# A change to a kernel

A Trainium2 kernel in Tile. Each change is traced through the code before it is run; then its result is given, and at the end why.

## The inputs

From the reference program:

~~~python
D_MODEL = 1024
BATCH = 1
SEQ = 512
DEPTH = 2
CTX_LEN = 256
GRID_W = 64
HEAD_DIM = 64
FOURIER_W = 256
FOURIER_GROUPS = 4
ATTN_HEADS = 6
ATTN_KV_HEADS = 2
ATTN_GROUP = ATTN_HEADS // ATTN_KV_HEADS
ATTN_W = ATTN_HEADS * HEAD_DIM
KV_W = ATTN_KV_HEADS * HEAD_DIM
RWKV_HEADS = 6
RWKV_W = RWKV_HEADS * HEAD_DIM
MIX_W = FOURIER_W + ATTN_W + RWKV_W
WINDOW = 128
BLOCK = 128
ROPE_BASE = 10000.0
DECAY_LORA = 64
ICLR_LORA = 64
GATE_LORA = 128
CONV_W = 3
FFN_DIM = 2752
N_MOD = 9
NORM_EPS = 1e-6
GN_EPS = 64e-5
IN_WIDTHS = (FOURIER_W, ATTN_W, KV_W, KV_W, RWKV_W, RWKV_W, RWKV_W, DECAY_LORA, DECAY_LORA, ICLR_LORA, ICLR_LORA, GATE_LORA)
IN_W = FOURIER_W + ATTN_W + 2 * KV_W + 3 * RWKV_W + 2 * DECAY_LORA + 2 * ICLR_LORA + GATE_LORA
kernel_name = 'hybrid_fourier_swa_rwkv7_prefix_dit'
_drawn_inputs = setup_inputs
def setup_inputs(seed: int = 0) -> dict:
    key = jax.random.key(seed)
    ks = jax.random.split(key, 32)
    L, D, F = DEPTH, D_MODEL, FFN_DIM
    f32 = jnp.float32
    def nrm(i, shape, scale):
        return jax.random.normal(ks[i], shape, f32) * scale
    return {
        'x': nrm(0, (BATCH, SEQ, D), 1.0),
        'c': nrm(1, (BATCH, D), 1.0),
        'ctx': nrm(2, (BATCH, CTX_LEN, D), 1.0),
        'c_ctx': nrm(3, (D,), 1.0),
        'mod_w': nrm(4, (L, D, N_MOD * D), 0.5 * D ** -0.5),
        'mod_b': nrm(5, (L, N_MOD * D), 0.02),
        'norm_g': 1.0 + nrm(6, (L, 6, D), 0.05),
        'ffn1_wi': nrm(7, (L, D, 2 * F), D ** -0.5),
        'ffn1_wo': nrm(8, (L, F, D), F ** -0.5),
        'mix_w_in': nrm(9, (L, D, IN_W), D ** -0.5),
        'mix_w_out': nrm(10, (L, MIX_W, D), MIX_W ** -0.5),
        'attn_sink': nrm(11, (L, ATTN_HEADS), 0.5),
        'rwkv_conv': nrm(12, (L, CONV_W, 3 * RWKV_W), 0.2).at[:, CONV_W // 2].add(1.0),
        'rwkv_w0': jax.random.uniform(ks[13], (L, 2, RWKV_W), f32, -6.0, 1.0),
        'rwkv_w2': nrm(14, (L, 2, DECAY_LORA, RWKV_W), 0.1),
        'rwkv_a0': nrm(15, (L, 2, RWKV_W), 0.5),
        'rwkv_a2': nrm(16, (L, 2, ICLR_LORA, RWKV_W), 0.5 * ICLR_LORA ** -0.5),
        'rwkv_g2': nrm(17, (L, GATE_LORA, RWKV_W), GATE_LORA ** -0.5),
        'rwkv_k_k': 0.85 + nrm(18, (L, RWKV_W), 0.05),
        'rwkv_k_a': 1.0 + nrm(19, (L, RWKV_W), 0.05),
        'rwkv_r_k': nrm(20, (L, RWKV_HEADS, HEAD_DIM), 0.1),
        'rwkv_ln_g': 1.0 + nrm(21, (L, RWKV_W), 0.05),
        'rwkv_ln_b': nrm(22, (L, RWKV_W), 0.02),
        'ffn2_wi': nrm(23, (L, D, 2 * F), D ** -0.5),
        'ffn2_wo': nrm(24, (L, F, D), F ** -0.5),
    }
def setup_inputs(seed=0):
    import zlib
    import numpy as np
    out = dict(_drawn_inputs(seed))
    spreads = {}
    factors = {'attn_sink': 64.0,
     'rwkv_w2': 4.426,
     'rwkv_k_k': 15.117,
     'rwkv_k_a': 3.852,
     'rwkv_ln_g': 13.609,
     'rwkv_ln_b': 33.991}
    for name, (base, spread) in spreads.items():
        noise = np.random.default_rng([zlib.crc32(name.encode()), seed]).standard_normal(out[name].shape)
        drawn = base * np.exp(spread * noise) if base else spread * noise
        out[name] = jnp.asarray(drawn.astype(out[name].dtype))
    for name, factor in factors.items():
        out[name] = (out[name] * factor).astype(out[name].dtype)
    return out
~~~

## The kernel

This version passes the check below. Parts that the changes do not touch are left out, as marked.

~~~python
from contextlib import ExitStack
import numpy as np
import concourse.bass as bass
import concourse.tile as tile
from concourse import mybir
F32 = mybir.dt.float32
F32R = mybir.dt.float32r
BF = mybir.dt.bfloat16
AF = mybir.ActivationFunctionType
OP = mybir.AluOpType
AX = mybir.AxisListType
PS = bass.MemoryType.PSUM
DR = bass.MemoryType.DRAM
D, S, CL, DEPTH, FFN = 1024, 512, 256, 2, 2752
NT = S + CL
FT = [(i, min(128, FFN - i)) for i in range(0, FFN, 128)]
LAT = [("l", i) for i in range(4)]
CTX = [("c", i) for i in range(2)]
def r32(ap):
    return ap.bitcast(F32)
TOTAL = {True: 250.0, False: 215.0}
class Net:
    def __init__(self, ctx, tc, a, out):
        self.ctx, self.tc, self.nc, self.a, self.out = ctx, tc, tc.nc, a, out
        nc = self.nc
        P = lambda n, **k: ctx.enter_context(self.pool(n, **k))
# ... lines 27 to 29 left out
        self.dp = P("dram", bufs=1, space=DR)
        self.dma = nc.sync.dma_start
        cp = self.cp
        self.ident = self.const("ident", [128, 128])
        self.eps = cp.tile([128, 1], F32, name="eps")
# ... lines 35 to 40 left out
        self.hT = None
        self.late = []
    marks = None
    def mark(self, label):
        if self.marks is not None:
            self.marks.append((label, self.nc.next_id()))
    def pool(self, name, bufs=1, **k):
        if k.get("space") != DR:
            k["reuse_waits"] = "tile"
        return self.tc.tile_pool(name=name, bufs=bufs, **k)
    def const(self, name, shape, key=None):
        t = self.cp.tile(shape, F32, name=name)
        self.dma(t, self.a[key or name])
        return t
    def layer_params(self, l):
        nc, a = self.nc, self.a
        st = self.xp.tile([128, 128], F32, name="prow", tag="prow", bufs=2)
# ... lines 58 to 64 left out
        ps = self.pst.tile([128, 512], F32, name="pm", tag="m")
        nc.tensor.transpose(ps[:, :128], st, self.ident)
        pc = self.cp.tile([128, 96], F32, name=f"pcol", bufs=2)
        nc.vector.tensor_copy(pc, ps[:, :96])
        return pc
    def cond(self):
        nc = self.nc
        rows = self.xp.tile([16, 128], F32, name="crow", tag="prow", bufs=2)
        self.dma(rows[0:8], self.a["c"][0].rearrange("(k p) -> k p", p=128))
        self.dma(rows[8:16], self.a["c_ctx"].rearrange("(k p) -> k p", p=128))
        sl = self.xp.tile([16, 128], F32, name="crow2", tag="prow", bufs=2)
        nc.scalar.activation(sl, rows, AF.Silu)
        ps = self.pst.tile([128, 512], F32, name="pm", tag="m")
        nc.tensor.transpose(ps[:, :16], sl, self.ident[:16, :16])
        cT = self.cp.tile([128, 16], F32, name="cT")
        nc.vector.tensor_copy(cT, ps[:, :16])
        self.cT = cT
        self.cTz = self.cp.tile([128, 8, 32], F32, name="cTz")
# ... lines 83 to 87 left out
    def behind(self, inst):
        if self.anchor is not None:
            self.tc.add_manual_dep(inst.ins, self.anchor.ins.name, mybir.DependencyInfo(
                mybir.DependencyClass.NoSync, mybir.DependencyReason.DATA), reason="spread over the recurrence")
    def mod_tiles(self, l):
        if l not in self.md:
            self.md[l] = [self.dp.tile([2, D], F32, name=f"md{l}_{m}") for m in range(9)]
            self.mcol[l] = self.cp.tile([128, 2, 9, 8], F32, name="mcol", bufs=2)
    def mod_steps(self, l, m, wp, pf):
# ... lines 97 to 99 left out
        for h in range(2):
            cs = slice(m * D + h * 512, m * D + (h + 1) * 512)
            st = {}
            def part(q, cs=cs, st=st):
                self.mark('mod')
                w = wp.tile([128, 4, 512], F32, name="wmod", bufs=2)
                self.dma(w, self.a["mod_w"][l, q * 512:(q + 1) * 512, cs].rearrange("(k p) c -> p k c", p=128))
                if q == 0:
                    st["ps"] = pf([128, 512])
                for g in range(4):
                    r = slice(32 * g, 32 * g + 32)
                    self.behind(nc.tensor.matmul(st["ps"][r], lhsT=self.cTz[:, 4 * q + g], rhs=w[:, g], start=(q == 0), stop=(q == 1),
                                     tile_position=(0, 32 * g)))
            def total(h=h, cs=cs, st=st):
                self.mark('modt')
                acc = wp.tile([128, 512], F32, name="macc", bufs=1)
# ... lines 116 to 128 left out
    def mod(self, l, ms, stg):
        nc = self.nc
        self.mod_tiles(l)
        ps = self.pst.tile([128, 512], F32, name="pmod", tag="m")
# ... lines 133 to 138 left out
        for kt in range(8):
            ts = []
            for m in ms:
                t = stg.tile([128, D], F32, name="stg", tag="stg")
# ... lines 143 to 155 left out
        pt = self.pst.tile([128, 4, 128], F32, name="pmT", tag="m")
# ... lines 157 to 162 left out
    def norm_cols(self, l, n, m_shift, m_scale):
        nc = self.nc
        pc, mc = self.pcol[l], self.mcol[l]
        A = self.sp.tile([128, 2, 8], F32, name="acol", tag="acol", bufs=2)
        g = pc[:, n * 8:(n + 1) * 8]
        for s in range(2):
            nc.vector.scalar_tensor_tensor(A[:, s], mc[:, s, m_scale], 1.0, g, op0=OP.add, op1=OP.mult)
        return {"l": (A[:, 0], mc[:, 0, m_shift]), "c": (A[:, 1], mc[:, 1, m_shift])}
    def gate_row(self, l, n, m, s, half):
        nc = self.nc
        t = self.xp.tile([128, D], F32, name="grow" + s, tag="grow" + s, bufs=1)
        src = self.md[l][m][(0 if s == "l" else 1), :]
        self.dma(t, bass.AP(tensor=src.tensor, offset=src.offset, ap=[[0, 128], [1, D]]))
        gb = self.rows("gb")
        src = self.a["norm_g"][l, n]
        self.dma(gb, bass.AP(tensor=src.tensor, offset=src.offset, ap=[[0, 128], [1, D]]))
        nc.vector.scalar_tensor_tensor(t, t, half, gb, op0=OP.mult, op1=OP.mult)
        return t
    def rows(self, name="xn"):
        return self.xp.tile([128, D], F32, name=name, tag="xn", bufs=4)
    def rstd(self, x, junk):
        nc = self.nc
        ss = self.sp.tile([128, 1], F32, name="ss")
        nc.scalar.activation(junk, x, AF.Square, accum_out=ss)
        sd = self.sp.tile([128, 1], F32, name="sd")
        nc.scalar.activation(sd, ss, AF.Sqrt, bias=self.eps, scale=1.0 / D)
        rs = self.sp.tile([128, 1], F32, name="rs")
        nc.vector.reciprocal(rs, sd)
        return rs
    def new_h(self):
        self.hT = {}
        for s, n in (("l", S), ("c", CL)):
            for p in ("h", "o"):
                self.hT[s, p] = self.hp.tile([128, 8, n], F32R, name=f"h{s}{p}", tag=f"h{s}{p}")
        self.xn = {}
    def prenorm(self, t, x, cols, xn):
        nc = self.nc
        s, i = t
        rs = self.rstd(x, xn)
        nc.vector.tensor_scalar(xn, x, rs, None, op0=OP.mult)
        self.xn[t] = xn
        if i % 2 == 0:
            return
        self.late.append([2, lambda: self.spread(s, i, cols[s])])
    def flush(self, rest=True):
        for e in self.late:
            e[0] -= 1
        while self.late and (rest or self.late[0][0] == 0):
            self.late.pop(0)[1]()
    def spread(self, s, i, cols):
        nc = self.nc
        A, B = cols
        pair = [self.xn[s, i - 1], self.xn[s, i]]
        n0 = (i - 1) * 128
        for k2 in range(4):
            ps = self.pst.tile([128, 2, 256], F32, name="ptr", tag="a")
            f = self.xp.tile([128, 2, 256], F32, name="hf", tag="hf", bufs=2)
            for k in range(2):
                kt = 2 * k2 + k
                for j in range(2):
                    nc.tensor.transpose(ps[:, k, j * 128:(j + 1) * 128], pair[j][:, kt * 128:(kt + 1) * 128], self.ident)
                nc.scalar.activation(f[:, k], ps[:, k], AF.Identity, bias=B[:, kt:kt + 1], scale=A[:, kt:kt + 1])
            hi, lo = (self.hT[s, p][:, 2 * k2:2 * k2 + 2, n0:n0 + 256] for p in "ho")
            (nc.gpsimd if k2 % 2 else nc.vector).tensor_copy(hi, f)
            nc.vector.tensor_sub(lo, f, r32(hi))
    def load_x(self, t):
        x = self.xp.tile([128, D], F32, name="xt", tag="xt")
        self.dma(x, self.xsrc[t])
        return x
    def start_norm(self, toks, cols):
        self.new_h()
        for t in toks:
            self.prenorm(t, self.load_x(t), cols, self.rows())
            self.flush()
    def residual(self, t, o, grow, xn):
        nc = self.nc
        rs = self.rstd(o, xn)
        x = self.load_x(t)
        nc.vector.scalar_tensor_tensor(o, o, rs, grow, op0=OP.mult, op1=OP.mult)
        nc.vector.tensor_add(x, x, o)
        return x
    def keep_x(self, t, x, name):
        d = self.dp.tile([128, D], F32, name=f"{name}_{t[0]}{t[1]}")
        self.dma(d, x)
        self.xsrc[t] = d
    def split_w(self, srcs, shape):
        nc = self.nc
        t, h, o = (self.rp.tile(shape, dt, name=n, tag=n, bufs=self.ring[n != "stg"])
                   for n, dt in (("stg", F32), ("wh", F32R), ("wo", F32R)))
        i = 0
        for src in srcs:
            if len(shape) == 2:
                self.dma(t[i:i + src.shape[0]], src)
                i += src.shape[0]
            else:
                self.dma(t[:, :, i:i + src.shape[-1]], src)
                i += src.shape[-1]
        nc.scalar.copy(h, t)
        nc.vector.tensor_sub(o, t, r32(h))
        return h, o
    def prod(self, ps, w, s, c0, n):
        j = 0
        for kt in range(8):
            for wp, hp in ((0, "h"), (0, "o"), (1, "h")):
                self.nc.tensor.matmul(ps[:, :n], lhsT=w[wp][:, kt], rhs=self.hT[s, hp][:, kt, c0:c0 + n],
                                      start=(j == 0), stop=(j == 23))
                j += 1
    def ffn(self, l, wi, wo, toks, post, mods=()):
        self.mark('ffn')
        nc, tc = self.nc, self.tc
        ctxs = any(s == "c" for s, _ in toks)
        wi = wi[l].rearrange("(k p) c -> p k c", p=128)
        wo = wo[l]
        mods = list(mods)
        with self.pool("ffn", bufs=1) as fp, self.pool("ring", side="right") as rp:
            self.rp, self.ring = rp, (3, 6)
            acc = {t: fp.tile([128, D], F32, name=f"acc{t[0]}{t[1]}") for t in toks}
            hT = self.hT
            tiles = FT[-1:] + FT[:-1]
            chunks = [tiles[:2]] + [tiles[i:i + 5] for i in range(2, len(tiles), 5)]
            for ci, ch in enumerate(chunks):
                g, units = [], []
                for c0, w in ch:
                    if w == 64:
                        ws = [self.split_w([wi[:, :, c0:c0 + w], wi[:, :, FFN + c0:FFN + c0 + w]], [128, 8, 128])]
                    else:
                        ws = [self.split_w([wi[:, :, c:c + w]], [128, 8, w]) for c in (c0, FFN + c0)]
                    units.append((w, ws))
                def gated(sg, cs, w, pg, pu):
                    if w == 64:
                        r = slice(64, 128)
                        nc.scalar.activation(sg[r, cs], pg[0:64], AF.Silu)
                        nc.vector.tensor_mul(sg[r, cs], sg[r, cs], pg[r])
                    else:
                        nc.scalar.activation(sg[:, cs], pg, AF.Silu)
                        nc.vector.tensor_mul(sg[:, cs], sg[:, cs], pu)
                parts = [("c", 0, CL)] if ctxs else []
                parts += [("l", 0, 256), ("l", 256, 256)] if ci == 0 else [("l", 0, S)]
                n = NT if ctxs else S
                sgs = [acc[t][:, :NT] for t in toks[-2:]] if ci == 0 else [None] * len(units)
                lat = {}
                for group in ([units] if ci == 0 else [[u] for u in units]):
                    for s, c0, m in (parts if ci == 0 else parts[::-1]):
                        for ui, (w, ws) in enumerate(units):
                            if (w, ws) not in group:
                                continue
                            if sgs[ui] is None:
                                sgs[ui] = fp.tile([128, NT], F32, name="sg", bufs=1)
                            sg = sgs[ui]
                            if s == "c":
                                pc = self.pst.tile([128, 2, CL], F32, name="pc", tag="m" if ci == 0 and ui else "c")
                                ps = [pc[:, j] for j in range(2)]
                            else:
                                if ui not in lat:
                                    lat[ui] = [self.pst.tile([128, 512], F32, name="pg", tag="a") for _ in ws]
# ... lines 318 to 322 left out
                for sg, (w, ws) in zip(sgs, units):
                    gh = fp.tile([128, NT], F32R, name="gh", bufs=5)
# ... lines 325 to 330 left out
                    else:
                        go = fp.tile([128, NT], F32R, name="go", bufs=5)
# ... lines 333 to 344 left out
                for t in toks:
                    t0 = t[1] * 128 + (S if t[0] == "c" else 0)
                    for hf in range(2):
                        cs = slice(hf * 512, hf * 512 + 512)
                        ps = self.pst.tile([128, 512], F32, name="po", tag="b")
                        for n, (x, y, r) in enumerate(todo):
                            nc.tensor.matmul(ps, lhsT=x[r, t0:t0 + 128], rhs=y[r, cs], start=(n == 0), stop=(n == len(todo) - 1))
                        if ci == 0:
                            nc.scalar.copy(acc[t][:, cs], ps)
                        else:
                            nc.vector.tensor_add(acc[t][:, cs], acc[t][:, cs], ps)
                    if ci == len(chunks) - 1:
                        self.flush(False)
                        post(t, acc[t])
            self.flush()
    def mixer(self, l, need_ctx):
        nc, tc, a = self.nc, self.tc, self.a
        self.l = l
        self.need_ctx = need_ctx
        win = a["mix_w_in"][l].rearrange("(k p) c -> p k c", p=128)
        hT = self.hT
        with self.pool("mixo", bufs=1) as mo:
            self.mo = mo
            self.sink = mo.tile([128, 2, 6], F32, name="sink")
# ... lines 369 to 371 left out
            w2t = [mo.tile([102, 384], F32, name=f"w2t{z}") for z in range(2)]
# ... lines 373 to 377 left out
            a2t = mo.tile([128, 384], F32, name="a2t")
            self.dma(a2t, a["rwkv_a2"][l].rearrange("z r c -> (z r) c"))
            g2t = mo.tile([128, 384], F32, name="g2t")
            self.dma(g2t, a["rwkv_g2"][l])
            oka = mo.tile([128, 3], F32, name="oka")
            pc = self.pcol[l]
            nc.vector.tensor_scalar(oka, pc[:, 84:87], -0.5, 1.0, op0=OP.mult, op1=OP.add)
            sel = mo.tile([128, 3, 6], F32, name="sel")
            self.dma(sel, a["sel"])
            self.zgd = self.dp.tile([128, NT], F32, name=f"zgd{l}")
            self.mixd = self.dp.tile([128, 8, NT], F32, name=f"mixd{l}")
            self.part = [self.dp.tile([128, D], F32, name=f"part{l}_{i}") for i in range(6)]
            self.rw = dict(w2t=w2t, a2t=a2t, g2t=g2t, oka=oka, sel=sel)
            bones = mo.tile([128, 128], F32, name="bones")
            self.dma(bones, a["bones"])
            self.rkd = self.dp.tile([128, 6, NT], F32, name=f"rkd{l}")
            self.bvd = self.dp.tile([128, 3, NT], F32, name=f"bvd{l}")
            self.vtd = self.dp.tile([2, 64, 12, 3, 64], F32, name=f"vtd{l}")
            self.qd = self.dp.tile([128, 3, NT], F32, name=f"qd{l}")
            self.twd = self.dp.tile([2, 102, NT], F32, name=f"twd{l}")
            self.zad = self.dp.tile([128, NT], F32, name=f"zad{l}")
            wm = mo.tile([128, 2, 128], F32, name="wm")
            self.dma(wm, a["wmask"])
            kf = mo.tile([128, NT], F32, name="kf")
            vt = mo.tile([128, 6, 128], F32, name="vt")
            self.att = (wm, kf, vt)
            with self.pool("ring", side="right") as rp, self.pool("psi", bufs=1, space=PS) as pi:
                self.rp, self.ring = rp, (3, 3)
                self.at = lambda shape, name="at": pi.tile(shape, F32, name=name, tag="at", bufs=5)
                def load(c0):
                    return self.split_w([win[:, :, c:c + w] for c, w in (c0 if isinstance(c0, list) else [(c0, 128)])], [128, 8, 128])
                def proj(c0, ctxs=True, w=None, pcx=None):
                    w = w or load(c0)
                    pl = pi.tile([128, 512], F32, name="pil", tag="pil", bufs=2)
                    for c in (0, 256) if pcx is not None else (0,):
                        self.prod(pl[:, c:], w, "l", c, 256 if pcx is not None else S)
                    if ctxs and pcx is None:
                        pcx = pi.tile([128, 512], F32, name="pic", tag="pic", bufs=1)
                        self.prod(pcx, w, "c", 0, CL)
                    return pl, pcx[:, :CL] if ctxs else None
                self.mark('inp')
                for z in range(2):
                    t = rp.tile([102, 384], F32, name="selT", bufs=1)
                    self.dma(t[96:102], a["selT"])
                    nc.gpsimd.tensor_mul(w2t[z][96:102], w2t[z][96:102], t[96:102])
                tw = [rp.tile([(102, 65)[z], NT], F32, name=f"tw{z}", bufs=1) for z in range(2)]
                def unit_keys():
                    parts = ((0, 512), (512, 256))
                    ss = [self.at([128, 512]) for _ in parts]
                    for p in range(3):
                        sq = rp.tile([128, NT], F32, name="sqk", tag="t3", bufs=2)
                        nc.scalar.activation(sq, ck[p], AF.Square, scale=pc[:, 81 + p:82 + p])
                        for q, (c0, w) in zip(ss, parts):
                            nc.tensor.matmul(q[96:102, :w], lhsT=sel[:, p], rhs=sq[:, c0:c0 + w], start=(p == 0), stop=(p == 2))
                    rk = tw[0][96:102]
                    for q, (c0, w) in zip(ss, parts):
                        nc.vector.tensor_scalar(rk[:, c0:c0 + w], q[96:102, :w], 1e-24, None, op0=OP.max)
                    nc.scalar.activation(rk, rk, AF.Sqrt)
                    nc.vector.reciprocal(rk, rk)
                    self.dma(self.twd[0, 96:102], rk)
                def conv(i, cv, ctxs, **first):
                    pl, pcx = proj(896 + 128 * i, ctxs=ctxs, **first)
                    w = [pc[:, 48 + 9 * j + i:49 + 9 * j + i] for j in range(3)]
                    for ps, c in ((pl, cv[:, :S]), (pcx, cv[:, S:])):
                        if ps is None:
                            continue
                        nc.scalar.mul(c, ps, w[1])
                        nc.vector.scalar_tensor_tensor(c[:, 1:], ps[:, :-1], w[0], c[:, 1:], op0=OP.mult, op1=OP.add)
                        nc.vector.scalar_tensor_tensor(c[:, :-1], ps[:, 1:], w[2], c[:, :-1], op0=OP.mult, op1=OP.add)
                    return cv
                n = NT if need_ctx else S
                ck, first = [], []
                for p in range(3):
                    w = load(896 + 128 * (3 + p))
                    first.append(dict(w=w, pcx=self.at([128, 512])))
                    self.prod(first[-1]["pcx"], w, "c", 0, CL)
                for p in range(3):
                    ck.append(conv(3 + p, rp.tile([128, NT], F32, name=f"ck{p}", bufs=1), True, **first[p]))
                    self.dma(self.rkd[:, 3 + p], ck[p])
                unit_keys()
                self.fourier(l, proj, need_ctx)
                self.mark('inp')
                pl, pcx = proj(2048)
                for z in range(2):
                    nc.scalar.activation(tw[z][0:64, :S], pl[z * 64:(z + 1) * 64], AF.Tanh)
                    nc.scalar.activation(tw[z][0:64, S:], pcx[z * 64:(z + 1) * 64], AF.Tanh)
                    nc.gpsimd.memset(tw[z][64:65], 1.0)
                    self.dma(self.twd[z, :65], tw[z][:65])
                pl, pcx = proj(2176)
                za = rp.tile([128, NT], F32, name="za", tag="t3", bufs=2)
# ... lines 468 to 471 left out
                zg = rp.tile([128, NT], F32, name="zg", tag="t3", bufs=2)
# ... lines 473 to 479 left out
                for p in range(3):
                    r = conv(p, rp.tile([128, NT], F32, name="r", bufs=1), need_ctx)
                    self.dma(self.rkd[:, p, :n], r[:, :n])
                    v = conv(6 + p, rp.tile([128, NT], F32, name="v", bufs=1), True)
                    vk = rp.tile([128, 6, 2, 64], F32, name="vk", tag="t3", bufs=2)
# ... lines 485 to 500 left out
    def qkv(self, l, proj, need_ctx):
        self.mark('qkv')
        nc, at, rp = self.nc, self.at, self.rp
        wm, kf, vt = self.att
        cos = rp.tile([128, S], F32, name="cos", bufs=1)
        sin = rp.tile([128, S], F32, name="sin", bufs=1)
        perm = rp.tile([128, 128], F32, name="perm", bufs=1)
# ... lines 508 to 510 left out
        def rope(ps, dst):
            raw = rp.tile([128, S], F32, name="raw", bufs=2)
            nc.scalar.copy(raw, ps)
            p2 = at([128, S])
            nc.tensor.matmul(p2, lhsT=perm, rhs=raw, start=True, stop=True)
            nc.vector.tensor_mul(dst, raw, cos)
            nc.vector.tensor_mul(raw, p2, sin)
            nc.gpsimd.tensor_add(dst, dst, raw)
        pl, pcx = proj(640)
        rope(pl, kf[:, :S])
        nc.scalar.copy(kf[:, S:], pcx)
        vf = rp.tile([128, NT], F32, name="vf", tag="t3", bufs=2)
        pl, pcx = proj(768)
# ... lines 524 to 530 left out
        for i in range(3):
            pl, pcx = proj([(256 + 64 * i, 64), (256 + 64 * (3 + i), 64)], ctxs=need_ctx)
            q = rp.tile([128, NT], F32, name="q", tag="t3", bufs=2)
# ... lines 534 to 538 left out
    def attention(self, need_ctx, at):
# ... lines 540 to 542 left out
        def scores(b, i, kv):
# ... lines 544 to 550 left out
            if kv == 0:
                q = ap.tile([128, 128], F32, name="q", bufs=2)
# ... lines 553 to 555 left out
            den = ap.tile([128, 4], F32, name="den", bufs=2)
            mx = ap.tile([128, 3], F32, name="mx", bufs=2)
# ... lines 558 to 574 left out
            p = ap.tile([128, 640], F32, name="pr", bufs=2)
# ... lines 576 to 586 left out
        def outputs(b, i, kv):
# ... lines 588 to 590 left out
            pb = ap.tile([128, 640], F32, name="ptb", bufs=1)
# ... lines 592 to 602 left out
            ob = ap.tile([128, 128], F32, name="ob", bufs=2)
# ... lines 604 to 612 left out
    def fourier(self, l, proj, need_ctx):
        self.mark('fou')
        nc, tc, at = self.nc, self.tc, self.at
        nt = 6 if need_ctx else 4
        with self.pool("fou", side="right") as fp:
            ch = fp.tile([128, 256], F32, name="chan")
            self.dma(ch, self.a["dftc"])
            tl = fp.tile([128, 2, 4, S], F32, name="dftl")
            self.dma(tl, self.a["dftl"])
            if need_ctx:
                tcx = fp.tile([128, 2, 2, CL], F32, name="dftx")
                self.dma(tcx, self.a["dftx"])
            for g in range(2):
                f = fp.tile([128, NT], F32, name="f", bufs=2)
                pl, pcx = proj(128 * g, ctxs=need_ctx)
                nc.scalar.copy(f[:, :S], pl)
                if need_ctx:
                    nc.scalar.copy(f[:, S:], pcx)
                zz = fp.tile([128, nt, 256], F32, name="zz")
                for t in range(0, nt, 2):
                    p = at([128, 2, 256])
                    for j in range(2):
                        nc.tensor.matmul(p[:, j], lhsT=f[:, (t + j) * 128:(t + j + 1) * 128], rhs=ch, start=True, stop=True)
                    nc.scalar.copy(zz[:, t:t + 2], p)
                for s, t0, n, tab in (("l", 0, 4, tl), ("c", 4, 2, None)):
                    if s == "c":
                        if not need_ctx:
                            continue
                        tab = tcx
                    w = n * 128
                    p = at([128, 512])
                    k = 0
                    for t in range(n):
                        for cs in range(2):
                            nc.tensor.matmul(p[:, :w], lhsT=zz[:, t0 + t, cs * 128:(cs + 1) * 128], rhs=tab[:, cs, t],
                                             start=(k == 0), stop=(k == 2 * n - 1))
                            k += 1
                    o = fp.tile([128, 512], F32, name="fo", bufs=1)
                    nc.vector.tensor_copy(o[:, :w], p[:, :w])
                    self.dma(self.mixd[:, g, t0 * 128:t0 * 128 + w], o[:, :w])
    def rwkv(self, l, need_ctx):
        self.mark('rw')
        nc, tc, a = self.nc, self.tc, self.a
        R = self.rw
        w2t, pc = R["w2t"], self.pcol[l]
        kappa = float(np.exp(np.float64(-0.5)))
        with self.pool("rw", bufs=1) as rp, self.pool("psr", bufs=1, space=PS) as pp:
            pa = lambda shape: pp.tile(shape, F32, name="pa", tag="pa", bufs=2)
            pb = lambda shape: pp.tile(shape, F32, name="pb", tag="pb", bufs=2)
            pz = lambda shape: pp.tile(shape, F32, name="pz", tag="pz", bufs=1)
            at = lambda shape: pp.tile(shape, F32, name="at", tag="at", bufs=2)
            pf = lambda shape: pp.tile(shape, F32, name="pf", tag="pf", bufs=1)
            cst = {}
            for n, shape in (("tri", [128, 2, 128]), ("mkb", [128, 2, 64]), ("mka", [128, 2, 128]), ("mko", [128, 2, 64]),
                             ("cen", [128, 128]), ("eye2", [128, 64])):
                cst[n] = rp.tile(shape, F32, name=n)
                self.dma(cst[n], a[n])
            sel = R["sel"]
            gneps = rp.tile([128, 1], F32, name="gneps")
            nc.vector.memset(gneps, 64e-5)
            hka = rp.tile([128, 3], F32, name="hka")
            nc.vector.tensor_scalar(hka, pc[:, 84:87], 0.5, None, op0=OP.mult)
            ha0 = rp.tile([128, 6], F32, name="ha0")
# ... lines 676 to 680 left out
            DX, AtB, BtB, KI = ([rp.tile([128, n, 128], F32, name=f"{nm}{i}") for i in range(2)]
                                for nm, n in (("DX", 12), ("AtB", 4), ("BtB", 4), ("KI", 4)))
            QB = rp.tile([128, 12, 128], F32, name="QB")
# ... lines 684 to 687 left out
            pace = {"work": 0.0, "next": 0.0, "busy": False}
            def mm(o, w, r, st=True, sp=True):
                inst = nc.tensor.matmul(o, lhsT=w, rhs=r, start=st, stop=sp)
                k, m, n = w.shape[0], int(np.prod(w.shape[1:])), int(np.prod(r.shape[1:]))
                pace["work"] += 4 * max(m, n / 2 if k == m == 64 else n) / 2400
                if not pace["busy"] and pace["work"] >= pace["next"]:
                    pace["busy"], self.anchor = True, inst
                    pump(pace["work"] / total)
                    pace["busy"], self.anchor = False, None
            def newZ(gi):
                if gi not in Z:
                    Z[gi] = rp.tile([128, 4, 3, 2, 64], F32, name="Z", bufs=1)
                return Z[gi]
            def stage_a(gi, z, t0, want_y):
                self.mark(f"A{gi}")
                W = 128 if want_y else 64
                MG = rp.tile([128, 3, 4, 2, 128], F32, name="MG", bufs=2)
                HB = self.hp.tile([128, 4096], F32, name="HB", tag=("hlh", "hlo")[gi % 2])
                BL, AA = (HB[:, i:i + 1536].rearrange("q (p c n) -> q p c n", p=3, c=4) for i in (0, 1536))
                LAB = HB[:, 3072:3840].rearrange("q (u n) -> q u n", n=64)
# ... lines 708 to 711 left out
                kr = rp.tile([128, 6, 256], F32, name="kr", bufs=1)
                self.dma(kr[:, i0:], self.rkd[:, i0:, t0:t0 + 256])
                tw = rp.tile([102, 256], F32, name="tw", bufs=1)
# ... lines 715 to 717 left out
                za = rp.tile([128, 256], F32, name="za", bufs=1)
                self.dma(za[zs], self.zad[zs, t0:t0 + 256])
                HC = self.hp.tile([128, 2048], F32, name="HC", tag=("hch", "hco")[gi % 2])
# ... lines 721 to 728 left out
                for p in range(3):
# ... lines 730 to 734 left out
                    ep = rp.tile([128, 4, 65], F32, name="ep", bufs=2)
                    em = rp.tile([128, 256], F32, name="em", bufs=2)
# ... lines 737 to 742 left out
                    kn = rp.tile([128, 256], F32, name="kn", bufs=2)
                    nc.vector.tensor_mul(kn, k, pn)
                    av = rp.tile([128, 256], F32, name="av", bufs=2)
                    nc.scalar.activation(av, ps[:, 1], AF.Tanh, bias=ha0[:, 3 * z + p:3 * z + p + 1], scale=0.5)
                    MR = rp.tile([128, 4, 128], F32, name="MR", bufs=2)
# ... lines 748 to 756 left out
                    kd = rp.tile([128, 256], F32, name="kd", bufs=2)
# ... lines 758 to 791 left out
            def stage_v(gi, t0):
                zt = newZ(gi)
                for h, rr in halves:
                    self.dma(zt[halves[1 - h][1], :, :, h, :], self.vtd[h, :, t0 // 64:t0 // 64 + 4])
            def stage_b(gi, z):
                self.mark(f"B{gi}")
                G = sets[gi]
                LAB = G["LAB"]
                HC = G["HC"]
                NM = HC[:, :768].rearrange("q (u n) -> q u n", n=64)
                LB, XB = (HC[:96, i:i + 256].rearrange("q (t s) -> q t s", t=16) for i in (768, 1024))
                nc.gpsimd.tensor_mul(NM, LAB, cst["mko"][:, z][:, None, :].to_broadcast([128, 12, 64]))
                blocks = [(hb, slice(hb * 16, hb * 16 + 16), slice(hb % 4 * 16, hb % 4 * 16 + 16)) for hb in range(8)]
                d0 = self.dp.tile([8, 12, 16, 16], F32, name=f"d0_{l}_{gi}")
# ... lines 806 to 821 left out
                d1 = self.dp.tile([8, 12, 16, 16], F32, name=f"d1_{l}_{gi}")
                self.dma(d1.rearrange("g u a b -> (g u) (a b)"), XB.rearrange("p a b -> p (a b)"))
                X = DX[gi % 2]
# ... lines 825 to 827 left out
            def stage_c(gi, z, want_y):
                self.mark(f"C{gi}")
                G = sets[gi]
                MG, D, AA, BL, NM = (G[n] for n in ("MG", "D", "AA", "BL", "NM"))
                W = 128 if want_y else 64
                for u0 in (0, 6):
# ... lines 834 to 837 left out
                    for h, rr in halves:
                        nc.scalar.copy(QB[rr, u0:u0 + 6, rr], ps[rr])
                def prod(w, r, p):
                    ps = pb([128, 4, 128])
                    for c in range(4):
                        mm(ps[:, c, :W], w[:, 4 * p + c], r[:, c, :W])
                    return ps[:, :, :W]
                U = {}
# ... lines 846 to 848 left out
                for it in range(3):
                    for p in range(3):
                        ps = prod(QB, U[p], p)
                        U[p] = rp.tile([128, 4, 128], F32, name="U", bufs=3)
# ... lines 853 to 863 left out
            def chain(gi, z, t0, want_y, more):
# ... lines 865 to 873 left out
                for si, c in enumerate(order):
# ... lines 875 to 880 left out
                    if si == 3:
                        carry[z] = rp.tile([128, 3, 64], F32, name=f"S{z}", bufs=1)
# ... lines 883 to 887 left out
                if want_y:
                    first = t0 not in ys
                    if first:
                        ys[t0] = rp.tile([128, 3, 256], F32, name="y", bufs=2)
# ... lines 892 to 936 left out
            def pre(gi):
                z, t0, wy, _ = groups[gi]
                stage_a(gi, z, t0, wy)
                stage_v(gi, t0)
                stage_b(gi, z)
# ... lines 942 to 954 left out
            def atts(n):
                while units and nu - len(units) < n:
                    units.pop(0)()
# ... lines 958 to 983 left out
    def wout(self, rp, stg, l, k, cs, name):
        nc, wo = self.nc, self.a["mix_w_out"][l]
        n = cs.stop - cs.start
        t = rp.tile([128, n], F32, name=stg, bufs=2 if n == D else 1)
# ... lines 988 to 993 left out
        w = [rp.tile([128, n], F32R, name=f"{name}{j}") for j in range(2)]
# ... lines 995 to 997 left out
    def split_mix(self, rp, src, n, bufs):
        nc = self.nc
        x = rp.tile([128, n, 128], F32, name="om", bufs=bufs)
        self.dma(x, src)
        m = rp.tile([128, n, 128], F32R, name="omh", bufs=bufs)
        nc.scalar.copy(m, x)
        lo = x.bitcast(F32R)
        nc.gpsimd.tensor_sub(lo, x, r32(m))
        return m, lo
    def out_part(self, qt, t, fl, pf):
        self.mark('outp')
        nc, rp, l = self.nc, fl["op"], self.l
# ... lines 1010 to 1013 left out
        ps = pf([128, 256])
# ... lines 1015 to 1019 left out
        o = rp.tile([128, 256], F32, name="oo", bufs=1)
        nc.scalar.copy(o, ps)
        self.dma(self.part[t][:, cs], o)
    def out_proj(self, l, need_ctx, post):
        self.mark('out')
        nc, tc = self.nc, self.tc
        with self.pool("ring", side="right") as rp:
            ws = [self.wout(rp, "stg", l, k, slice(0, D), f"w{k}") for k in range(5, 8)]
            for t in (CTX if need_ctx else []) + [LAT[i] for i in (2, 3, 0, 1)]:
# ... lines 1029 to 1033 left out
                o = rp.tile([128, D], F32, name="o", bufs=2)
                self.dma(o, self.part[t0 // 128])
                for hf in range(2):
                    cs = slice(hf * 512, hf * 512 + 512)
                    ps = self.pst.tile([128, 512], F32, name="po", tag="b")
# ... lines 1039 to 1043 left out
                    nc.vector.tensor_add(o[:, cs], o[:, cs], ps)
                self.flush(False)
                post(t, o)
            self.flush()
    def main(self):
        st = ExitStack()
        self.xp = st.enter_context(self.pool("x", bufs=2))
        ps = st.enter_context(self.pool("ps", bufs=1, space=PS))
        bufs = {"a": 4, "b": 2, "c": 1, "m": 1}
        class PT:
            def tile(self, shape, dt, name, tag):
                return ps.tile(shape, dt, name=name, tag=tag, bufs=bufs[tag])
        self.pst = PT()
        return st
    def stager(self, rp):
        net = self
        class R:
            def tile(self, shape, dt, name, tag):
                return rp.tile(shape, dt, name=name, tag=tag, bufs=net.ring[0])
        return R()
    def run(self, stop=None):
        tc, nc, a = self.tc, self.nc, self.a
        self.pcol, self.grow = {}, {}
        done = object()
        def grows(l, n, m, streams, half):
            for s in streams:
                self.grow[s] = self.gate_row(l, n, m, s, half)
        def mods(l, *ms):
            return lambda rp: self.mod(l, ms, self.stager(rp))
        def after(nxt, first):
            st = {}
            def post(t, o):
                xn = self.rows()
                x = self.residual(t, o, self.grow[t[0]], xn)
                if stop == first:
                    d = self.out[0, t[1] * 128:(t[1] + 1) * 128, :]
                    if t[0] == "l":
                        self.dma(d, x)
                    return
                if nxt is None:
                    self.dma(self.out[0, t[1] * 128:(t[1] + 1) * 128, :], x)
                    return
                if not st:
                    self.new_h()
                    st["c"] = self.norm_cols(*nxt)
                if not (t[0] == "c" and first == f"x1_{DEPTH - 1}"):
                    self.keep_x(t, x, first)
                self.prenorm(t, x, st["c"], xn)
            return post
        with self.main():
            self.cond()
            self.pcol[0] = self.layer_params(0)
            with self.pool("ms", bufs=4) as mp:
                self.mod(0, (0, 1), mp)
            self.start_norm(CTX + LAT, self.norm_cols(0, 0, 0, 1))
            hooks = [mods(0, 2, 3), mods(0, 4),
                     lambda rp: grows(0, 1, 2, "lc", 0.5)]
            self.ffn(0, a["ffn1_wi"], a["ffn1_wo"], CTX + LAT, after((0, 2, 3, 4), "x1_0"), hooks)
        if stop == "x1_0":
            return
        for l in range(DEPTH):
            lastl = l == DEPTH - 1
            toks = LAT if lastl else CTX + LAT
            ss = "l" if lastl else "lc"
            tail = ExitStack()
            tp = tail.enter_context(self.pool("tail", side="right"))
            self.tail = [tp.tile([128, 3, 256], F32R, name=f"tail{j}") for j in range(2)]
            self.mixer(l, not lastl)
            with self.main():
# ... lines 1113 to 1120 left out
                else:
                    def h0(rp):
                        self.pcol[l + 1] = self.layer_params(l + 1)
                    hooks = [h0, lambda rp: grows(l, 5, 8, ss, 0.5)]
                    self.ffn(l, a["ffn2_wi"], a["ffn2_wo"], toks, after((l + 1, 0, 0, 1), f"x3_{l}"), hooks)
                    if stop == f"x3_{l}":
                        return
                    self.ffn(l + 1, a["ffn1_wi"], a["ffn1_wo"], CTX + LAT, after((l + 1, 2, 3, 4), f"x1_{l + 1}"),
                             [lambda rp: grows(l + 1, 1, 2, "lc", 0.5)])
                    if stop == f"x1_{l + 1}":
                        return
def consts():
    f = np.float32
    c = {"ident": np.eye(128, dtype=f)}
    n_freq = 16
    inv = (f(10000.0) ** (-np.arange(n_freq, dtype=f) / f(n_freq))).astype(f)
    row = np.repeat(np.arange(S // 64), 64).astype(f)
    col = np.tile(np.arange(64), S // 64).astype(f)
    ang = np.concatenate([row[:, None] * inv, col[:, None] * inv], -1).astype(f)
    co, si = np.cos(ang).astype(f).T, np.sin(ang).astype(f).T
    c["ropec"] = np.concatenate([co, co] * 2, 0)
    c["ropes"] = np.concatenate([-si, si] * 2, 0)
    p = np.arange(128)
    c["perm"] = (p[:, None] == (p[None] ^ 32)).astype(f)
    q, k = p[:, None], p[None]
    c["wmask"] = np.stack([np.where(k >= q, 0, -1e30), np.where(k <= q, 0, -1e30)], 1).astype(f)
    def dft(n):
        t = 2 * np.pi * (np.outer(np.arange(n), np.arange(n)) % n) / n
        return np.cos(t), np.sin(t)
    cc, cs = dft(64)
    z = np.zeros((64, 64))
    c["dftc"] = np.concatenate([np.block([[cc, z], [z, cc]]), np.block([[cs, z], [z, cs]])], 1).astype(f)
    for nm, n in (("dftl", S), ("dftx", CL)):
        a, b = dft(n)
        t = np.stack([a, -b]) / np.sqrt(n * 64.0)
        c[nm] = t.reshape(2, n // 128, 128, n).transpose(2, 0, 1, 3).astype(f)
    same = (q // 64) == (k // 64)
    c["tri"] = np.stack([same & (q <= k), same & (q >= k)], 1).astype(f)
    s, t = (p % 64)[:, None], np.arange(64)[None]
    r, t = (p % 64)[:, None], np.arange(64)[None]
    strict = [t < r, t > r]
    c["mkb"] = np.stack([r <= t, r >= t], 1).astype(f)
    one = np.ones((64, 64))
    c["mka"] = np.stack([np.block([[one, m[:64]], [m[:64], one]]) for m in strict], 1).astype(f)
    c["eye2"] = (r == t).astype(f)
    c["mko"] = np.stack([m & (r // 16 != t // 16) for m in strict[::-1]], 1).astype(f)
    c["bones"] = same.astype(f)
    c["cen"] = (np.eye(128) - same / 64.0).astype(f)
    h = np.arange(6)
    c["sel"] = (2 * np.arange(3)[None, :, None] + (p // 64)[:, None, None] == h).astype(f)
    c["selT"] = c["sel"].transpose(2, 1, 0)
    c["sel4"] = (((p % 32)[:, None] == np.arange(2)) | (p == 2)[:, None]).astype(f)
    c["eye16"] = np.tile(np.eye(16, dtype=f).reshape(1, 256), (96, 1))
    return {n: np.ascontiguousarray(v, dtype=f) for n, v in c.items()}
_INS = ['x', 'c', 'ctx', 'c_ctx', 'mod_w', 'mod_b', 'norm_g', 'ffn1_wi', 'ffn1_wo', 'mix_w_in', 'mix_w_out',
        'attn_sink', 'rwkv_conv', 'rwkv_w0', 'rwkv_w2', 'rwkv_a0', 'rwkv_a2', 'rwkv_g2', 'rwkv_k_k', 'rwkv_k_a',
        'rwkv_r_k', 'rwkv_ln_g', 'rwkv_ln_b', 'ffn2_wi', 'ffn2_wo']
def build(inputs, stop=None):
# ... lines 1179 to 1181 left out
    data = {n: np.ascontiguousarray(inputs[n]) for n in _INS}
    data.update(consts())
    for name, v in data.items():
        arrays[f"in_{name}_dram"] = v
        args[name] = nc.dram_tensor(f"in_{name}_dram", v.shape, mybir.dt.from_np(v.dtype), kind="ExternalInput").ap()
    out = nc.dram_tensor("out_0_dram", (1, S, D), F32, kind="ExternalOutput").ap()
# ... lines 1188 to 1190 left out
def kernel(**inputs):
    from concourse.bass_utils import run_bass_kernel_spmd as _run
    nc, arrays = build(inputs)
    r = _run(nc, [arrays], core_ids=[0])
    return r.results[0]["out_0_dram"]
~~~

## The check

Each version is built for the chip and then run in the instruction-level simulator with its race detector on. The run must end, and the outputs must be finite and agree with the reference within bounds. A version can fail by a data race, a semaphore race, a deadlock, NaN or inf, wrong values, a read of memory that it has not written, or a refusal by the build. The simulator fills memory that was never written with NaN and refuses most reads of bytes that still belong to an earlier tile. Tile gives a tile its slot at its first write; tiles of one tag take their slots in the order in which the code first writes them, while other ready work may be reordered; a deadlock over slots is found when the kernel is built.

## Change 1, to the kernel above

~~~diff
--- before.py
+++ after.py
@@ -267,7 +267,7 @@
                 self.nc.tensor.matmul(ps[:, :n], lhsT=w[wp][:, kt], rhs=self.hT[s, hp][:, kt, c0:c0 + n],
                                       start=(j == 0), stop=(j == 23))
                 j += 1
-    def ffn(self, l, wi, wo, toks, post, mods=()):
+    def ffn(self, l, wi, wo, toks, post, mods=(), early=None):
         self.mark('ffn')
         nc, tc = self.nc, self.tc
         ctxs = any(s == "c" for s, _ in toks)
@@ -303,6 +303,8 @@
                 lat = {}
                 for group in ([units] if ci == 0 else [[u] for u in units]):
                     for s, c0, m in (parts if ci == 0 else parts[::-1]):
+                        if (s, c0) == ("l", 256):
+                            self.flush()
                         for ui, (w, ws) in enumerate(units):
                             if (w, ws) not in group:
                                 continue
@@ -356,7 +358,20 @@
                     if ci == len(chunks) - 1:
                         self.flush(False)
                         post(t, acc[t])
-            self.flush()
+            if early:
+                sg = fp.tile([128, NT], F32, name="sg", bufs=1)
+                early(sg)
+                self.flush()
+    def early_keys(self, l, raw):
+        nc = self.nc
+        win = self.a["mix_w_in"][l].rearrange("(k p) c -> p k c", p=128)
+        self.kcd = self.dp.tile([128, NT], F32, name=f"kcd{l}")
+        for p in range(3):
+            w = self.split_w([win[:, :, 1280 + 128 * p:1408 + 128 * p]], [128, 8, 128])
+            ps = self.pst.tile([128, 512], F32, name="pc", tag="c")
+            self.prod(ps, w, "c", 0, CL)
+            nc.scalar.copy(raw[:, p * CL:(p + 1) * CL], ps[:, :CL])
+        self.dma(self.kcd, raw)
     def mixer(self, l, need_ctx):
         nc, tc, a = self.nc, self.tc, self.a
         self.l = l
@@ -406,8 +421,8 @@
                 self.at = lambda shape, name="at": pi.tile(shape, F32, name=name, tag="at", bufs=5)
                 def load(c0):
                     return self.split_w([win[:, :, c:c + w] for c, w in (c0 if isinstance(c0, list) else [(c0, 128)])], [128, 8, 128])
-                def proj(c0, ctxs=True, w=None, pcx=None):
-                    w = w or load(c0)
+                def proj(c0, ctxs=True, pcx=None):
+                    w = load(c0)
                     pl = pi.tile([128, 512], F32, name="pil", tag="pil", bufs=2)
                     for c in (0, 256) if pcx is not None else (0,):
                         self.prod(pl[:, c:], w, "l", c, 256 if pcx is not None else S)
@@ -435,8 +450,8 @@
                     nc.scalar.activation(rk, rk, AF.Sqrt)
                     nc.vector.reciprocal(rk, rk)
                     self.dma(self.twd[0, 96:102], rk)
-                def conv(i, cv, ctxs, **first):
-                    pl, pcx = proj(896 + 128 * i, ctxs=ctxs, **first)
+                def conv(i, cv, ctxs, pcx=None):
+                    pl, pcx = proj(896 + 128 * i, ctxs=ctxs, pcx=pcx)
                     w = [pc[:, 48 + 9 * j + i:49 + 9 * j + i] for j in range(3)]
                     for ps, c in ((pl, cv[:, :S]), (pcx, cv[:, S:])):
                         if ps is None:
@@ -446,13 +461,11 @@
                         nc.vector.scalar_tensor_tensor(c[:, :-1], ps[:, 1:], w[2], c[:, :-1], op0=OP.mult, op1=OP.add)
                     return cv
                 n = NT if need_ctx else S
-                ck, first = [], []
+                ck = []
+                kc = rp.tile([128, NT], F32, name="kc", tag="t3", bufs=2)
+                self.dma(kc, self.kcd)
                 for p in range(3):
-                    w = load(896 + 128 * (3 + p))
-                    first.append(dict(w=w, pcx=self.at([128, 512])))
-                    self.prod(first[-1]["pcx"], w, "c", 0, CL)
-                for p in range(3):
-                    ck.append(conv(3 + p, rp.tile([128, NT], F32, name=f"ck{p}", bufs=1), True, **first[p]))
+                    ck.append(conv(3 + p, rp.tile([128, NT], F32, name=f"ck{p}", bufs=1), True, pcx=kc[:, p * CL:(p + 1) * CL]))
                     self.dma(self.rkd[:, 3 + p], ck[p])
                 unit_keys()
                 self.fourier(l, proj, need_ctx)
@@ -1044,7 +1057,6 @@
                     nc.vector.tensor_add(o[:, cs], o[:, cs], ps)
                 self.flush(False)
                 post(t, o)
-            self.flush()
     def main(self):
         st = ExitStack()
         self.xp = st.enter_context(self.pool("x", bufs=2))
@@ -1098,7 +1110,8 @@
             self.start_norm(CTX + LAT, self.norm_cols(0, 0, 0, 1))
             hooks = [mods(0, 2, 3), mods(0, 4),
                      lambda rp: grows(0, 1, 2, "lc", 0.5)]
-            self.ffn(0, a["ffn1_wi"], a["ffn1_wo"], CTX + LAT, after((0, 2, 3, 4), "x1_0"), hooks)
+            self.ffn(0, a["ffn1_wi"], a["ffn1_wo"], CTX + LAT, after((0, 2, 3, 4), "x1_0"), hooks,
+                     lambda raw: self.early_keys(0, raw))
         if stop == "x1_0":
             return
         for l in range(DEPTH):
@@ -1126,7 +1139,7 @@
                     if stop == f"x3_{l}":
                         return
                     self.ffn(l + 1, a["ffn1_wi"], a["ffn1_wo"], CTX + LAT, after((l + 1, 2, 3, 4), f"x1_{l + 1}"),
-                             [lambda rp: grows(l + 1, 1, 2, "lc", 0.5)])
+                             [lambda rp: grows(l + 1, 1, 2, "lc", 0.5)], lambda raw: self.early_keys(l + 1, raw))
                     if stop == f"x1_{l + 1}":
                         return
 def consts():
~~~

### Trace

1. The hunks in order.
   - `ffn` gains `early=None`.
   - In the chunk loop, `self.flush()` is called when `(s, c0) == ("l", 256)`. It touches `self.late`, the `hT` tiles, PSUM tag "a", and tag "hf".
   - The closing `self.flush()` of `ffn` becomes conditional: with `early`, an "sg" tile, the callback, then a flush; without it, nothing.
   - New `early_keys`: three weight splits through the ring, PSUM tag "c", `raw` [128, 768], DRAM `kcd{l}`.
   - `proj` and `conv` lose `w`; `pcx` may now be an SBUF slice.
   - `mixer` loads `kc` (tag "t3") from `kcd` in place of three products into "at" tiles.
   - `out_proj` loses its closing `self.flush()`.
   - Two `ffn1` calls pass `early`.

2. `early_keys` columns. p = 0, 1, 2 read `win` columns 1280:1408, 1408:1536, 1536:1664. `conv(3 + p)` uses 896 + 128·(3 + p) = 1280, 1408, 1536, so they agree. `raw` columns 0:256, 256:512, 512:768 are all written before `self.dma(self.kcd, raw)`. Each copy is ScalarE reading PSUM and writing SBUF, which is legal. The later `kc` slices use the same offsets, so every byte has a writer.

3. Are the context columns of `hT` ready when `early_keys` reads them? In `ffn` with tokens c0, c1, l0, l1, l2, l3, `flush(False)` runs before each `post`. After c1 the entry has count 2; before l0 it is 1; before l1 it is 0 and `spread("c", 1)` runs. It writes all eight `kt` for columns 0:256, in both "h" and "o". `self.prod(ps, w, "c", 0, CL)` needs exactly these. The pair (l2, l3) is still pending there and is not read; the flush after `early` writes it. This ordering holds up.

4. Which `kcd` does the mixer of each layer read? Layer 0 gets it from the first `ffn` call, layer 1 from the `l + 1` call, which runs before the loop variable advances. Both are written before that layer's `self.dma(kc, self.kcd)`.

5. `kc` in tag "t3", two buffers: first written ahead of the "sqk" tiles, and last read by `conv(5)`, which comes before `unit_keys()`. "sqk" p = 0 takes the other slot, and p = 1 can wait for `kc` or the first "sqk"; neither waits on a later tile. In `conv`, `nc.scalar.mul(c, ps, w[1])` and the two VectorE calls now have SBUF inputs starting at partition 0, the same quadrant. `proj` with `pcx` given runs two products of n = 256 into `pl[:, 0:]` and `pl[:, 256:]`; `self.prod` writes `ps[:, :256]` of each. No gap in `pl`.

6. Does a flush in the middle of chunk 0 run out of "a" slots? FT's last tile has width 2752 − 21·128 = 64, so `tiles[:2]` gives one `ws` for unit 0 and two for unit 1: three "pg" tiles. `bufs["a"]` is 4, so one slot is left for the four "ptr" tiles of `spread`. Each "ptr" is consumed by its own ScalarE activations, which need nothing from the held "pg" tiles, so the four can pass through the free slot in turn if slots come from the free ones. How slots are handed out is not visible in the printed lines; no cycle follows from them.

7. What is pending when each `ffn` starts? After `start_norm`, `flush()` has its default `rest=True`, so nothing is pending in the first `ffn`. After `ffn2` of layer 0 (no `early`), tokens ended with l2, l3, so the pair for columns 256:512 is pending. The next `ffn`'s chunk 0 walks `parts` = ("c", 0, 256), ("l", 0, 256), ("l", 256, 256), and the flush lands just before the third. Columns 256:512 are then written before being read. The new placement suits that order of tokens.

8. Does the same hold after `out_proj`? Its loop is `(CTX if need_ctx else []) + [LAT[i] for i in (2, 3, 0, 1)]`. For layer 0:
   - c0: nothing. c1: `prenorm` appends c(0,1) with count 2.
   - l2: count 1. l3: count 0, spread c; then `post` appends l(2,3) with `i = 3`, count 2.
   - l0: count 1. l1: count 0, `spread("l", 3)` with n0 = 256 writes columns 256:512; then `post` appends l(0,1) with `i = 1`, count 2.
   - The loop ends. The removed `self.flush()` was the line that would have run `spread("l", 1)`, whose n0 is 0.
   So the pending pair is columns 0:256, the opposite half from step 7.

9. The following `ffn2` at chunk 0. Trip 1: ("c", 0): context columns, written. Trip 2: ("l", 0): the test `(s, c0) == ("l", 256)` is false, so no flush; this part covers latent columns 0:256. Trip 3: ("l", 256): the flush runs and writes columns 0:256, after trip 2 has been emitted. Lines 318 to 322, where the product is called, are left out, but the part carries `c0 = 0` with width 256 and `prod` takes `self.hT[s, hp][:, kt, c0:c0 + n]`.

10. Does anything else write `hT["l", ...]` columns 0:256 before trip 2? `new_h()` in `post` makes fresh tiles when c0 of `out_proj` is handled. Only `spread` writes them. Within this `ffn`, the `flush(False)` before `post` comes in the last chunk, far later. Lines 1113 to 1120 around the calls are left out and unchanged; no printed line there closes it. In layer 1, with `need_ctx` false, order 2, 3, 0, 1 leaves the same half pending.

11. What do those bytes hold? Tile traces dependencies in code order, so the trip 2 matmuls get no dependency on a write coded after them; that write must wait for them instead. The tile took its slot when `spread("l", 3)` wrote columns 256:512. Tags "hlh" and "hlo" were last used by `HB` in `stage_a`, so columns 0:256 hold the recurrence's old bytes. The stated simulator refuses most reads of bytes that still belong to an earlier tile. No schedule mends this.

12. Weighing. Step 9 is certain on every schedule and met in layer 0's `ffn2`, ahead of the output. The slot question of step 6 is possible only under an allocation rule that is not shown. Finite wrong values would need the stale read to be allowed. The forecast is a refused read of unwritten `hT` latent columns 0:256.

Verdict before the run: it reads memory that it has not written, or goes out of bounds (chance of passing: 4 in 100).

### Result

The version read memory that it had not written, or went out of bounds.

~~~text
RuntimeError: Attempt to read data for sbuf tensor hlh_11593 (id: 1201) accessed memory that's potentially conflicting with
  - HB_9028 (line 718, 
~~~

## Trying a fix

Steps 8 to 11 found it. hlh_11593 is the latent "h" tile that out_proj's posts made; HB_9028 is the recurrence tile formerly holding those bytes. Columns 0:256 are read before the flush fixed at 256. The flush has to precede the part that reads the pending half.

~~~diff
--- before.py
+++ after.py
@@ -204,5 +204,5 @@
         if i % 2 == 0:
             return
-        self.late.append([2, lambda: self.spread(s, i, cols[s])])
+        self.late.append([2, lambda: self.spread(s, i, cols[s]), (s, (i - 1) * 128)])
     def flush(self, rest=True):
         for e in self.late:
@@ -304,5 +304,5 @@
                 for group in ([units] if ci == 0 else [[u] for u in units]):
                     for s, c0, m in (parts if ci == 0 else parts[::-1]):
-                        if (s, c0) == ("l", 256):
+                        if any(e[2] == (s, c0) for e in self.late):
                             self.flush()
                         for ui, (w, ws) in enumerate(units):
~~~

After out_proj the pending entry carries ("l", 0), so spread is coded after the context part and before the first latent product. At that point no "pg" tile of this ffn is held, so its four "ptr" tiles meet four "a" slots. After ffn2 the entry carries ("l", 256), as before. The remaining risk is an early_keys or mixer fault that the first stop hid; the printed offsets and writers there agree, so passing is likely. Chance of passing: 85 in 100.

The patched version passed the check.

The pass confirms that flushing before the part that reads the pending half cures the fault, with the deletion in `out_proj` kept; the patched version was not run on a chip. After `out_proj`, `spread` is now coded ahead of every latent product in chunk 0. Taking `LAT` in plain order in `out_proj` is another place to mend, untested and dependent on left-out lines.

## Why change 1 failed

The rule comes from the stated check: most reads of bytes that still belong to an earlier tile are refused, and this one was. Before the change, the closing `self.flush()` in `out_proj` and in `ffn` wrote the last pair before any later consumer, whichever half it was.

The fault is not only the simulator's: the code places the write after the read, so on a chip the matmuls would use stale recurrence data. The version was not run on one.

The trace in hindsight. Step 9 decided it, resting on the count in step 8; the tile that step 11 expected to find in those bytes is the one that the run named.

Steps 8 to 10 assume that the unprinted lines 1113 to 1120 call `out_proj` and then `ffn2`, and step 9 assumes that lines 318 to 322 pass `c0` to `prod`; the results fit both.

Step 6's doubt about "a" slots is settled: the failing version was built and reached the simulator, and the patched version, which passed, still flushes with "pg" tiles held when the pending half is 256.

To carry over. When a closing flush moves into the next consumer, work out which piece is still pending for every producer order, here LAT order and 2, 3, 0, 1, and check that the flush precedes the first read of that piece.
